# A change to a kernel

A Trainium2 kernel in Tile. Each change is traced through the code before it is run; then its result is given, and at the end why.

## The inputs

From the reference program:

~~~python
D_MODEL = 1024
BATCH = 1
SEQ = 256
DEPTH = 2
EPS = 1e-6
MIX_WIDTH = 512
N_BRANCH = 4
RET_HEADS = 4
RET_DK = MIX_WIDTH // RET_HEADS
RET_DV = MIX_WIDTH // RET_HEADS
RET_CHUNK = 128
ROPE_BASE = 10000.0
CONV_CH = MIX_WIDTH
CONV_WIDTH = 31
GMLP_CH = MIX_WIDTH
GMLP_GROUPS = 4
GMLP_GROUP_CH = GMLP_CH // GMLP_GROUPS
GMLP_CHUNK = 128
SWA_HEADS = 8
SWA_KV_HEADS = 2
SWA_GROUP = SWA_HEADS // SWA_KV_HEADS
SWA_HEAD_DIM = MIX_WIDTH // SWA_HEADS
SWA_WINDOW = 128
SWA_BLOCK = 128
REL_BUCKETS = 32
REL_MAX_DIST = 128
D_FF = ((8 * D_MODEL + 3 * 256 - 1) // (3 * 256)) * 256
RET_COLS = 4 * MIX_WIDTH
CONV_COLS = 2 * CONV_CH
GMLP_COLS = 2 * GMLP_CH
SWA_COLS = (SWA_HEADS + 2 * SWA_KV_HEADS) * SWA_HEAD_DIM
GATE_COLS = N_BRANCH * D_MODEL
IN_COLS = RET_COLS + CONV_COLS + GMLP_COLS + SWA_COLS + GATE_COLS
IN_SPLITS = [RET_COLS, RET_COLS + CONV_COLS, RET_COLS + CONV_COLS + GMLP_COLS,
             RET_COLS + CONV_COLS + GMLP_COLS + SWA_COLS]
~~~

The reference program's inputs, by name, type and shape:

~~~text
x: float32 [1, 256, 1024]
rel_bias: float32 [32, 8]
norm1_g: float32 [2, 1024]
w_in: float32 [2, 1024, 8960]
ret_gn_g: float32 [2, 512]
conv_w: float32 [2, 31, 1, 512]
conv_b: float32 [2, 512]
conv_ln_g: float32 [2, 512]
conv_ln_b: float32 [2, 512]
gmlp_ln_g: float32 [2, 512]
gmlp_ln_b: float32 [2, 512]
gmlp_ws: float32 [2, 4, 128, 128]
gmlp_bs: float32 [2, 4, 128]
swa_q_g: float32 [2, 64]
swa_k_g: float32 [2, 64]
swa_sinks: float32 [2, 8]
w_branch: float32 [2, 4, 512, 1024]
w_out: float32 [2, 1024, 1024]
norm2_g: float32 [2, 1024]
w_ffn_in: float32 [2, 1024, 5632]
w_ffn_out: float32 [2, 2816, 1024]
~~~

## The kernel

This version passes the check below. Parts that the changes do not touch are left out, as marked.

~~~python
import math
from contextlib import ExitStack
import concourse.bass as bass
import concourse.tile as tile
from concourse import mybir
from concourse._compat import with_exitstack
F32 = mybir.dt.float32
F32R = mybir.dt.float32r
AF = mybir.ActivationFunctionType
ALU = mybir.AluOpType
PSUM = bass.MemoryType.PSUM
DRAM = bass.MemoryType.DRAM
P = 128
D = 1024
T = 2
L = 2
W = 512
D_FF = 2816
TAPS = 31
EPS = 1e-6
NEG = -1e30
# ... lines 22 to 25 left out
FF_CHUNKS = (512, 512, 512, 512, 512, 256)
UNIT = 2048
C_QG, C_KG, C_CB, C_LG, C_LB, C_GB, C_SK, C_CW = 0, 1, 2, 6, 10, 14, 18, 26
NCOLS = C_CW + 4 * TAPS
K_COS, K_SIN, K_DEC, K_TRI = 0, 256, 512, 2048
NCONST = 2176
def unit_plan():
    plan = []
    def cols(mat, c0):
        plan.append((mat, 0, c0, 4, 512))
        plan.append((mat, 512, c0, 4, 512))
# ... lines 37 to 45 left out
    for n in range(2):
        cols("w_out", n * 512)
    def ff_in(j):
        for base in (0, D_FF):
            if FF_CHUNKS[j] == 512:
                cols("w_ffn_in", base + j * 512)
            else:
                plan.append(("w_ffn_in", 0, base + j * 512, 8, 256))
    def ff_out(j):
        for r in range(0, FF_CHUNKS[j], 256):
            plan.append(("w_ffn_out", j * 512 + r, 0, 2, 1024))
    ff_in(0)
    for j in range(1, len(FF_CHUNKS)):
        ff_in(j)
        ff_out(j - 1)
    ff_out(len(FF_CHUNKS) - 1)
    return plan
PLAN = unit_plan()
NU = len(PLAN)
class Kernel:
    def __init__(self, ctx, tc, a, out):
        self.tc, self.nc, self.a, self.out = tc, tc.nc, a, out
        pool = lambda name, **k: ctx.enter_context(tc.tile_pool(name=name, **k))
# ... lines 69 to 75 stand in the diff
        self.acc = pool("acc", bufs=4, space=PSUM)
        self.mid = pool("mid", bufs=4, space=PSUM)
        self.dr = pool("dr", bufs=1, space=DRAM)
        self.units = {}
        self.next_load = 0
    def load(self, i):
        nc = self.nc
        l, u = divmod(i, NU)
        _, _, _, kb, n = PLAN[u]
        raw = self.raw.tile([P, UNIT], F32, tag="raw", name="raw")
        nc.sync.dma_start(out=raw, in_=self.a["wu"][l, u])
        halves = []
        for s in range(2):
            h = self.hl.tile([P, UNIT // 2], F32R, tag="h", name="wh")
            lo = self.hl.tile([P, UNIT // 2], F32R, tag="l", name="wl")
            src = raw[:, s * 1024 : (s + 1) * 1024]
            nc.scalar.copy(h, src)
            nc.vector.tensor_tensor(out=lo, in0=src, in1=h.bitcast(F32), op=ALU.subtract)
            halves.append((h, lo))
        self.units[i] = (halves, kb, n)
    def ahead(self, upto):
        while self.next_load < min(upto, L * NU):
            with self.tc.high_priority(offset=HP):
                self.load(self.next_load)
            self.next_load += 1
    def take(self, n):
        i = self.pos
        self.pos += n
        self.ahead(self.pos + LOOK)
        return [self.units.pop(i + k) for k in range(n)]
    def mm(self, ps, act, k, unit, uk, n0, n, start, stop):
        nc = self.nc
        halves, kb, width = unit
        per = kb // 2
        h, lo = halves[uk // per]
        c = (uk % per) * width + n0
        hs, ls = h[:, c : c + n], lo[:, c : c + n]
        xh, xl = act[:, 0, k, :], act[:, 1, k, :]
        nc.tensor.matmul(ps, xh, hs, start=start, stop=False)
        nc.tensor.matmul(ps, xh, ls, start=False, stop=False)
        nc.tensor.matmul(ps, xl, hs, start=False, stop=stop)
    def cols(self, act, t, units, ps, k0=0, last=8):
        n = units[0][2]
        k = k0
        for u in units:
            for uk in range(u[1]):
                self.mm(ps[:, :n], act[t], k, u, uk, 0, n, k == 0, k == last - 1)
                k += 1
    def bank(self, pool=None, tag="mid"):
        return (pool or self.mid).tile([P, 512], F32, tag=tag, name=tag)
    def abank(self):
        return self.bank(self.acc, "acc")
    def work(self, name):
        return self.wk.tile([P, 512], F32, tag="wk", name=name)
    def small(self, name, n=10):
        return self.sm.tile([P, n], F32, tag="s" + str(n), name=name, bufs=1 if n == P else 3)
    def transpose4(self, src):
        ps = self.bank()
        for b in range(4):
            self.nc.tensor.transpose(ps[:, b * P : (b + 1) * P], src[:, b * P : (b + 1) * P], self.ident)
        return ps
    def split(self, dst, k0, src, scale):
        nc = self.nc
        h, lo = dst[:, 0, k0 : k0 + 4, :], dst[:, 1, k0 : k0 + 4, :]
        s = src.rearrange("p (k m) -> p k m", k=4)
        nc.scalar.activation(h, s, AF.Copy, scale=scale)
        if scale == 1.0:
            nc.vector.tensor_tensor(out=lo, in0=s, in1=h.bitcast(F32), op=ALU.subtract)
        else:
            nc.vector.scalar_tensor_tensor(
                out=lo, in0=s, scalar=scale, in1=h.bitcast(F32), op0=ALU.mult, op1=ALU.subtract
            )
    def rsqrt(self, out, v):
        n = v.shape[1]
        self.nc.gpsimd.tensor_tensor(out=out, in0=v, in1=self.nhalf[:, :n], op=ALU.pow)
    def act_tile(self, t):
# ... lines 152 to 161 stand in the diff
            nc.scalar.activation(
                hn[n], x[:, n * 512 : (n + 1) * 512], AF.Square, scale=1.0 / 32.0, accum_out=ms[:, n : n + 1]
            )
        nc.vector.tensor_scalar(
            out=ms[:, 2:3], in0=ms[:, 0:1], scalar1=ms[:, 1:2], scalar2=EPS, op0=ALU.add, op1=ALU.add
        )
        self.rsqrt(ms[:, 3:4], ms[:, 2:3])
        for n in range(2):
            s = slice(n * 512, (n + 1) * 512)
# ... lines 171 to 181 stand in the diff
        self.x = [cp.tile([P, D], F32, name=f"x{t}") for t in range(T)]
# ... lines 183 to 192 stand in the diff
        nc, cp, a = self.nc, self.cp, self.a
        c = cp.tile([P, NCONST], F32, name="const")
        self.const = c
# ... lines 196 to 234 stand in the diff
        jk = self.small("swsqk", 128)
        ms = self.small("swms")
        nc.scalar.activation(junk, psq, AF.Square, scale=0.125)
        nc.scalar.activation(jk, pskv[:, 0:P], AF.Square, scale=0.125)
        X = mybir.AxisListType.X
        nc.vector.tensor_reduce(out=ms[:, 0:8], in_=junk.rearrange("p (h d) -> p h d", d=64), axis=X, op=ALU.add)
        nc.vector.tensor_reduce(out=ms[:, 8:10], in_=jk.rearrange("p (h d) -> p h d", d=64), axis=X, op=ALU.add)
        nc.vector.tensor_scalar(out=ms, in0=ms, scalar1=EPS, scalar2=None, op0=ALU.add)
        rs = self.small("swrs")
        self.rsqrt(rs, ms)
        qn = self.work("swqn")
        kn = self.small("swkn", 128)
        nc.vector.tensor_tensor(
            out=qn.rearrange("p (j v d) -> p v j d", j=4, v=2),
            in0=psq.rearrange("p (v j d) -> p v j d", v=2, j=4),
            in1=rs[:, 0:8].rearrange("p (v j) -> p v j", v=2).unsqueeze(3).broadcast_to([P, 2, 4, 64]),
            op=ALU.mult,
        )
        nc.vector.tensor_tensor(
            out=kn.rearrange("p (v d) -> p v d", v=2),
            in0=pskv[:, 0:P].rearrange("p (v d) -> p v d", v=2),
            in1=rs[:, 8:10].unsqueeze(2).broadcast_to([P, 2, 64]),
# ... lines 257 to 262 stand in the diff
        qT = self.work("swqT")
        nc.scalar.copy(qT, pq)
        nc.vector.tensor_scalar(
            out=self.skT[:, t * P : (t + 1) * P], in0=pk[:, :P], scalar1=self.derived[:, 0:1], scalar2=None, op0=ALU.mult
        )
        self.sqT[t] = qT
    def swa_soft(self, t):
# ... lines 270 to 272 left out
        sc = self.b8.tile([P, 8, nk], F32, tag="b8", name="sc")
        mx = self.small("mx", 8)
        qT = self.sqT[t]
        for j0 in (0, 2):
            banks = [self.bank() for _ in range(2)]
# ... lines 278 to 284 left out
            for j in (j0, j0 + 1):
                for v in range(2):
                    h = 4 * v + j
                    nc.vector.tensor_tensor_reduce(
                        out=sc[:, h, :], in0=banks[v][:, (j - j0) * nk : (j - j0 + 1) * nk],
                        in1=self.bias[:, h, b0:256], scale=1.0, scalar=NEG,
                        op0=ALU.add, op1=ALU.max, accum_out=mx[:, h : h + 1],
                    )
        nm = self.small("nm", 8)
        sk = self.col[:, C_SK : C_SK + 8]
        nc.vector.tensor_tensor(out=mx, in0=mx, in1=sk, op=ALU.max)
        nc.vector.tensor_scalar(out=nm, in0=mx, scalar1=-1.0, scalar2=None, op0=ALU.mult)
        es = self.small("es", 8)
        nc.vector.tensor_tensor(out=es, in0=sk, in1=mx, op=ALU.subtract)
        nc.scalar.activation(es, es, AF.Exp)
        den = self.small("den", 8)
        for h in range(8):
            nc.scalar.activation(
                sc[:, h, :], sc[:, h, :], AF.Exp, bias=nm[:, h : h + 1], accum_out=den[:, h : h + 1]
            )
# ... lines 305 to 311 stand in the diff
            for h0 in (0, 4):
                ps = self.bank()
                for h in range(h0, h0 + 4):
                    nc.tensor.transpose(
# ... lines 316 to 321 stand in the diff
            for kb in range(t + 1):
                nc.tensor.matmul(
                    po[:, h * 64 : (h + 1) * 64], pT[:, kb, h, :], self.sv[:, kb, v * 64 : (v + 1) * 64],
                    start=(kb == 0), stop=(kb == t),
                )
        y = self.work("swy")
        nc.vector.tensor_tensor(
# ... lines 329 to 344 stand in the diff
        if k0 == 0:
            self.ca = self.cp.tile([P, 4, T * P], F32, tag="ca", name="ca")
            for c in range(4):
                nc.scalar.activation(
                    self.ca[:, c, :], self.uT[:, c, TAPS - 1 : TAPS - 1 + T * P], AF.Identity,
                    scale=w[:, c, TAPS - 1 : TAPS], bias=self.derived[:, 1 + c : 2 + c],
                )
        for k in range(k0, min(k1, TAPS - 1)):
            for c in range(4):
                nc.vector.scalar_tensor_tensor(
                    out=self.ca[:, c, :], in0=self.uT[:, c, k : k + T * P], scalar=w[:, c, k : k + 1],
                    in1=self.ca[:, c, :], op0=ALU.mult, op1=ALU.add,
                )
    def layer_stats(self, src, eps, groups=1):
        nc = self.nc
        st = self.small("bst", 6 * groups)
        mv = self.small("bmv", 2 * groups)
        n = src.shape[1] // groups
        for g in range(groups):
            nc.vector.bn_stats(out=st[:, 6 * g : 6 * g + 6], in_=src[:, g * n : (g + 1) * n])
            nc.vector.bn_aggr(out=mv[:, 2 * g : 2 * g + 2], in_=st[:, 6 * g : 6 * g + 6])
        mvv = mv.rearrange("p (g c) -> p g c", c=2)
        rs = self.small("rs", 2 * groups)
        nc.vector.tensor_scalar(out=rs[:, :groups], in0=mvv[:, :, 1], scalar1=eps, scalar2=None, op0=ALU.add)
        self.rsqrt(rs[:, groups:], rs[:, :groups])
        return mvv, rs[:, groups:]
    def normed(self, dst, src, mvv, rs, groups):
        nc = self.nc
        nb = self.small("nb", groups)
        nc.vector.scalar_tensor_tensor(
            out=nb, in0=mvv[:, :, 0], scalar=-1.0, in1=rs, op0=ALU.mult, op1=ALU.mult
        )
        n = src.shape[1] // groups
        for g in range(groups):
            nc.scalar.activation(
# ... lines 380 to 386 stand in the diff
            nc.tensor.transpose(ps[:, c * P : (c + 1) * P], self.ca[:, c, t * P : (t + 1) * P], self.ident)
# ... lines 388 to 393 stand in the diff
            s = slice(c * P, (c + 1) * P)
            nc.scalar.activation(
                z[:, s], ps2[:, s], AF.Identity,
                scale=self.col[:, C_LG + c : C_LG + c + 1], bias=self.col[:, C_LB + c : C_LB + c + 1],
# ... lines 398 to 405 stand in the diff
        r1, r2 = self.work("r1"), self.work("r2")
        v = ps.rearrange("p (h d) -> p h d", h=4)
        nc.vector.tensor_tensor(out=r1.rearrange("p (h d) -> p h d", h=4), in0=v, in1=cos, op=ALU.mult)
        r2v = r2.rearrange("p (h d) -> p h d", h=4)
        for half in range(2):
            o = half * 64
            s = sin[:, o : o + 64].unsqueeze(1).broadcast_to([P, 4, 64])
            nc.vector.tensor_tensor(
# ... lines 414 to 421 stand in the diff
        g = self.work("rg")
        nc.scalar.activation(th, ps, AF.Tanh, scale=0.5)
        nc.vector.scalar_tensor_tensor(out=g, in0=th, scalar=1.0, in1=ps, op0=ALU.add, op1=ALU.mult)
        nc.vector.tensor_tensor(out=g, in0=g, in1=self.rows[:, 0, :], op=ALU.mult)
        self.rg[t] = g
    def ret_scores(self):
        nc = self.nc
        qT, kT = self.rqk[:, 0], self.rqk[:, 1]
        self.rs = self.b8.tile([P, 4, 384], F32, tag="b8", name="rsc")
        for h in range(4):
            ps = self.bank()
            nc.tensor.matmul(ps[:, 0:256], kT[:, h, 0:P], qT[:, h, :], start=True, stop=True)
# ... lines 434 to 440 stand in the diff
            o = ps[:, h * P : (h + 1) * P]
            vs = slice(h * P, (h + 1) * P)
            if t == 0:
                nc.tensor.matmul(o, self.rs[:, h, 0:P], self.rv[0][:, vs], start=True, stop=True)
            else:
                nc.tensor.matmul(o, self.rs[:, h, P : 2 * P], self.rv[0][:, vs], start=True, stop=False)
                nc.tensor.matmul(o, self.rs[:, h, 2 * P : 3 * P], self.rv[1][:, vs], start=False, stop=True)
        mvv, rs = self.layer_stats(ps, EPS, 4)
# ... lines 449 to 455 stand in the diff
        nc.scalar.activation(s, ps, AF.Square, scale=math.sqrt(0.044715))
        nc.vector.scalar_tensor_tensor(out=s, in0=s, scalar=1.0, in1=ps, op0=ALU.add, op1=ALU.mult)
        nc.scalar.activation(s, s, AF.Tanh, scale=math.sqrt(2.0 / math.pi))
        nc.vector.scalar_tensor_tensor(out=z, in0=s, scalar=1.0, in1=ps, op0=ALU.add, op1=ALU.mult)
        return z
    def gm_v(self, t, ps):
        nc = self.nc
        v = self.gelu2(ps, "gv")
        mvv, rs = self.layer_stats(v, 4.0 * EPS)
        nc.vector.tensor_scalar(
            out=v, in0=v, scalar1=mvv[:, 0, 0:1], scalar2=rs[:, 0:1], op0=ALU.subtract, op1=ALU.mult
        )
# ... lines 468 to 474 stand in the diff
            s = slice(g * P, (g + 1) * P)
            nc.tensor.matmul(ps[:, s], self.ws[:, g, :], self.gv[t][:, s], start=True, stop=True)
        for g in range(4):
            s = slice(g * P, (g + 1) * P)
            nc.vector.scalar_tensor_tensor(
# ... lines 480 to 562 stand in the diff
            ps = self.chunk(hT)
            for t in range(T):
                th[t, n] = self.work("gth")
                self.nc.scalar.activation(th[t, n], ps[t], AF.Tanh, scale=0.5)
# ... lines 567 to 701 stand in the diff
def hybrid_trunk(ctx: ExitStack, tc: tile.TileContext, a, out):
    Kernel(ctx, tc, a, out).run()
def shape_constants():
    import numpy as np
# ... lines 706 to 720 left out
    tri = (idx[None, :] >= idx[:, None]).astype(np.float64)
    const = np.concatenate([cos2, sin2, dec.reshape(P, -1), tri], 1).astype(np.float32)
# ... lines 723 to 728 left out
    hot = ((np.arange(32)[:, None] == bucket[None, :]) & valid[None, :]).astype(np.float32)
    jmask = np.tile(np.where(valid, 0.0, NEG).astype(np.float32)[None], (8, 1))
    return const, hot, jmask, np.eye(P, dtype=np.float32)
def kernel(**inputs):
# ... lines 733 to 742 left out
        for u, (m, r0, c0, kb, n) in enumerate(PLAN):
            blk = mats[m][r0 : r0 + kb * P, c0 : c0 + n]
            wu[l, u] = blk.reshape(kb, P, n).transpose(1, 0, 2).reshape(P, UNIT)
    cols = np.empty((L, P, NCOLS), f32)
# ... lines 747 to 754 left out
    const, hot, jmask, ident = shape_constants()
# ... lines 756 to 774 left out
~~~

## The check

Each version is built for the chip and then run in the instruction-level simulator with its race detector on. The run must end, and the outputs must be finite and agree with the reference within bounds. A version can fail by a data race, a semaphore race, a deadlock, NaN or inf, wrong values, a read of memory that it has not written, or a refusal by the build. The simulator fills memory that was never written with NaN and refuses most reads of bytes that still belong to an earlier tile. Tile gives a tile its slot at its first write; tiles of one tag take their slots in the order in which the code first writes them, while other ready work may be reordered; a deadlock over slots is found when the kernel is built.

## Change 1, to the kernel above

~~~diff
--- before.py
+++ after.py
@@ -69,7 +69,7 @@
         self.cp = pool("cp", bufs=1)
         self.raw = pool("raw", bufs=2)
         self.hl = pool("hl", bufs=8)
-        self.wk = pool("wk", bufs=11)
+        self.wk = pool("wk", bufs=14)
         self.b8 = pool("b8", bufs=2)
         self.sm = pool("sm", bufs=4)
         self.yp = pool("yp", bufs=4)
@@ -152,10 +152,9 @@
         return self.cp.tile([P, 2, 8, P], F32R, tag=f"hT{t}", name=f"hT{t}")
     def y_tile(self):
         return self.yp.tile([P, 2, 4, P], F32R, tag="yT", name="yT")
-    def norm(self, t, g):
-        nc = self.nc
-        x = self.x[t]
-        hT = self.act_tile(t)
+    def norm(self, t):
+        nc = self.nc
+        x, g = self.x[t], self.ng
         ms = self.small("ms")
         hn = [self.work("hn") for _ in range(2)]
         for n in range(2):
@@ -171,11 +170,15 @@
             nc.vector.scalar_tensor_tensor(
                 out=hn[n], in0=x[:, s], scalar=ms[:, 3:4], in1=g[:, s], op0=ALU.mult, op1=ALU.mult
             )
-            self.split(hT, 4 * n, self.transpose4(hn[n]), 1.0)
-        return hT
+        def late():
+            hT = self.act_tile(t)
+            for n in range(2):
+                self.split(hT, 4 * n, self.transpose4(hn[n]), 1.0)
+            return hT
+        return late
     def load_norm(self, l, which):
         g = self.cp.tile([P, D], F32, tag="ng", name="ng")
-        self.nc.gpsimd.dma_start(out=g, in_=self.a["norms"][l, which : which + 1, :].broadcast_to([P, D]))
+        self.nc.sync.dma_start(out=g, in_=self.a["norms"][l, which : which + 1, :].broadcast_to([P, D]))
         return g
     def setup(self):
         nc, cp, a = self.nc, self.cp, self.a
@@ -183,10 +186,11 @@
         self.ident = cp.tile([P, P], F32, name="ident")
         self.nhalf = cp.tile([P, 10], F32, name="nhalf")
         nc.gpsimd.memset(self.nhalf, -0.5)
-        nc.scalar.dma_start(out=self.x[0], in_=a["x"][0:P])
+        nc.sync.dma_start(out=self.x[0], in_=a["x"][0:P])
+        nc.scalar.dma_start(out=self.ident, in_=a["ident"])
         self.ng = self.load_norm(0, 0)
-        nc.scalar.dma_start(out=self.ident, in_=a["ident"])
-        nc.scalar.dma_start(out=self.x[1], in_=a["x"][P : 2 * P])
+        self.ahead(1)
+        nc.sync.dma_start(out=self.x[1], in_=a["x"][P : 2 * P])
         self.uT = cp.tile([P, 4, TAPS - 1 + T * P], F32, name="uT")
         nc.gpsimd.memset(self.uT[:, :, : TAPS - 1], 0.0)
     def constants(self):
@@ -196,39 +200,40 @@
         rel = cp.tile([32, 8], F32, name="rel")
         hot = self.wk.tile([32, 384], F32, tag="wk", name="hot")
         jm = self.wk.tile([8, 384], F32, tag="wk", name="jm")
-        nc.gpsimd.dma_start(out=rel, in_=a["rel_bias"])
-        nc.gpsimd.dma_start(out=hot, in_=a["hot"])
-        nc.gpsimd.dma_start(out=jm, in_=a["jmask"])
+        nc.sync.dma_start(out=rel, in_=a["rel_bias"])
+        nc.sync.dma_start(out=hot, in_=a["hot"])
+        nc.sync.dma_start(out=jm, in_=a["jmask"])
         ps = self.bank()
         nc.tensor.matmul(ps[:8, :384], rel, hot, start=True, stop=True)
         r8 = self.wk.tile([8, 384], F32, tag="wk", name="r8")
         nc.vector.tensor_tensor(out=r8, in0=ps[:8, :384], in1=jm, op=ALU.add)
         rd = self.dr.tile([8, P, 384], F32, name="rd")
-        nc.gpsimd.dma_start(out=rd, in_=r8.unsqueeze(1).broadcast_to([8, P, 384]))
+        nc.sync.dma_start(out=rd, in_=r8.unsqueeze(1).broadcast_to([8, P, 384]))
         self.bias = cp.tile([P, 8, 256], F32, name="bias")
         skew = bass.AP(rd.tensor, rd.offset + 127, ap=[[383, P], [P * 384, 8], [1, 256]])
-        nc.gpsimd.dma_start(out=self.bias, in_=skew)
-        nc.gpsimd.dma_start(out=c, in_=a["const"])
+        nc.sync.dma_start(out=self.bias, in_=skew)
+        nc.sync.dma_start(out=c, in_=a["const"])
     def layer_constants(self, l):
         nc, cp, a = self.nc, self.cp, self.a
         self.col = cp.tile([P, NCOLS], F32, tag="col", name="col")
-        nc.gpsimd.dma_start(out=self.col, in_=a["cols"][l])
+        nc.sync.dma_start(out=self.col, in_=a["cols"][l])
         self.derived = cp.tile([P, 5], F32, tag="derived", name="derived")
-        nc.vector.scalar_tensor_tensor(
-            out=self.derived[:, 0:1], in0=self.col[:, C_QG : C_QG + 1], scalar=0.125,
-            in1=self.col[:, C_KG : C_KG + 1], op0=ALU.mult, op1=ALU.mult,
+        qk = self.derived[:, 0:1]
+        nc.gpsimd.tensor_scalar(
+            out=qk, in0=self.col[:, C_QG : C_QG + 1], scalar1=0.125, scalar2=None, op0=ALU.mult
         )
-        nc.vector.tensor_scalar(
+        nc.gpsimd.tensor_tensor(out=qk, in0=qk, in1=self.col[:, C_KG : C_KG + 1], op=ALU.mult)
+        nc.gpsimd.tensor_scalar(
             out=self.derived[:, 1:5], in0=self.col[:, C_CB : C_CB + 4], scalar1=2.0, scalar2=None, op0=ALU.mult
         )
     def layer_rows(self, l):
         nc, cp, a = self.nc, self.cp, self.a
         self.rows = cp.tile([P, 3, W], F32, tag="rows", name="rows")
-        nc.gpsimd.dma_start(out=self.rows, in_=a["rows"][l : l + 1].broadcast_to([P, 3, W]))
+        nc.sync.dma_start(out=self.rows, in_=a["rows"][l : l + 1].broadcast_to([P, 3, W]))
         self.ws = cp.tile([P, 4, P], F32, tag="ws", name="ws")
-        nc.gpsimd.dma_start(out=self.ws, in_=a["wsT"][l])
+        nc.sync.dma_start(out=self.ws, in_=a["wsT"][l])
         tri = self.const[:, K_TRI : K_TRI + P].unsqueeze(1).broadcast_to([P, 4, P])
-        nc.vector.tensor_tensor(out=self.ws, in0=self.ws, in1=tri, op=ALU.mult)
+        nc.gpsimd.tensor_tensor(out=self.ws, in0=self.ws, in1=tri, op=ALU.mult)
     def swa_qk(self, t, psq, pskv):
         nc = self.nc
         junk = self.work("swsq")
@@ -257,6 +262,9 @@
             op=ALU.mult,
         )
         nc.scalar.copy(self.sv[:, t, :], pskv[:, P : 2 * P])
+        return qn, kn
+    def swa_qkT(self, t, qn, kn):
+        nc = self.nc
         pq = self.transpose4(qn)
         pk = self.bank()
         nc.tensor.transpose(pk[:, :P], kn, self.ident)
@@ -305,7 +313,7 @@
         nc.vector.tensor_tensor(out=den, in0=den, in1=es, op=ALU.add)
         nc.vector.reciprocal(den, den)
         return sc, den
-    def swa_out(self, t, sc, den, dst):
+    def swa_pT(self, t, sc):
         nc = self.nc
         pT = self.b8.tile([P, t + 1, 8, P], F32, tag="b8", name="pT")
         for kb in range(t + 1):
@@ -316,6 +324,9 @@
                         ps[:, (h - h0) * P : (h - h0 + 1) * P], sc[:, h, kb * P : (kb + 1) * P], self.ident
                     )
                 nc.scalar.copy(pT[:, kb, h0 : h0 + 4, :], ps.rearrange("p (h m) -> p h m", h=4))
+        return pT
+    def swa_pv(self, t, pT, den):
+        nc = self.nc
         po = self.bank()
         for h in range(8):
             v = h // 4
@@ -329,16 +340,18 @@
             out=y.rearrange("p (h d) -> p h d", h=8), in0=po.rearrange("p (h d) -> p h d", h=8),
             in1=den.unsqueeze(2).broadcast_to([P, 8, 64]), op=ALU.mult,
         )
-        self.split(dst, 0, self.transpose4(y), 1.0)
-    def conv_in(self, t, psa, psg):
+        return y
+    def conv_gate(self, psa, psg):
         nc = self.nc
         th = self.work("cvth")
         nc.scalar.activation(th, psg, AF.Tanh, scale=0.5)
         u = self.work("cvu")
         nc.vector.scalar_tensor_tensor(out=u, in0=th, scalar=1.0, in1=psa, op0=ALU.add, op1=ALU.mult)
+        return u
+    def conv_uT(self, t, u):
         ps = self.transpose4(u)
         o = TAPS - 1 + t * P
-        nc.scalar.copy(self.uT[:, :, o : o + P], ps.rearrange("p (c m) -> p c m", c=4))
+        self.nc.scalar.copy(self.uT[:, :, o : o + P], ps.rearrange("p (c m) -> p c m", c=4))
     def conv_taps(self, k0, k1):
         nc = self.nc
         w = self.col[:, C_CW : C_CW + 4 * TAPS].rearrange("p (c k) -> p c k", c=4)
@@ -380,7 +393,7 @@
                 dst[:, g * n : (g + 1) * n], src[:, g * n : (g + 1) * n], AF.Identity,
                 scale=rs[:, g : g + 1], bias=nb[:, g : g + 1],
             )
-    def conv_out(self, t, dst):
+    def conv_norm(self, t):
         nc = self.nc
         ps = self.bank()
         for c in range(4):
@@ -388,6 +401,9 @@
         mvv, rs = self.layer_stats(ps, 4.0 * EPS)
         cn = self.work("cvn")
         self.normed(cn, ps, mvv, rs, 1)
+        return cn
+    def conv_act(self, t, cn):
+        nc = self.nc
         ps2 = self.transpose4(cn)
         z, th = self.work("cvz"), self.work("cvt")
         for c in range(4):
@@ -398,8 +414,8 @@
             )
         nc.scalar.activation(th, z, AF.Tanh, scale=0.5)
         nc.vector.scalar_tensor_tensor(out=z, in0=th, scalar=1.0, in1=z, op0=ALU.add, op1=ALU.mult)
-        self.split(dst, 0, z, 0.5)
-    def rotary(self, t, ps, dst):
+        self.emit_y(1, t, z, 0.5)
+    def rotary(self, t, ps):
         nc = self.nc
         cos = self.const[:, K_COS + t * P : K_COS + (t + 1) * P].unsqueeze(1).broadcast_to([P, 4, P])
         sin = self.const[:, K_SIN + t * P : K_SIN + (t + 1) * P]
@@ -414,8 +430,7 @@
                 out=r2v[:, :, o : o + 64], in0=v[:, :, 64 - o : 128 - o], in1=s, op=ALU.mult
             )
         nc.vector.tensor_tensor(out=r1, in0=r1, in1=r2, op=ALU.add)
-        pt = self.transpose4(r1)
-        nc.scalar.copy(dst[:, :, t * P : (t + 1) * P], pt.rearrange("p (h m) -> p h m", h=4))
+        return r1
     def ret_gate(self, t, ps):
         nc = self.nc
         th = self.work("rth")
@@ -434,7 +449,7 @@
             nc.tensor.matmul(ps[:, 256:384], kT[:, h, P : 2 * P], qT[:, h, P : 2 * P], start=True, stop=True)
             d = self.const[:, K_DEC + 384 * h : K_DEC + 384 * (h + 1)]
             nc.vector.tensor_tensor(out=self.rs[:, h, :], in0=ps[:, :384], in1=d, op=ALU.mult)
-    def ret_out(self, t, dst):
+    def ret_out(self, t):
         nc = self.nc
         ps = self.bank()
         for h in range(4):
@@ -449,7 +464,7 @@
         y = self.work("ry")
         self.normed(y, ps, mvv, rs, 4)
         nc.vector.tensor_tensor(out=y, in0=y, in1=self.rg[t], op=ALU.mult)
-        self.split(dst, 0, self.transpose4(y), 0.5)
+        return y
     def gelu2(self, ps, name):
         nc = self.nc
         s, z = self.work(name + "s"), self.work(name)
@@ -468,7 +483,7 @@
         nc.vector.tensor_tensor(out=v, in0=v, in1=self.rows[:, 1, :], op=ALU.mult)
         nc.vector.tensor_tensor(out=v, in0=v, in1=self.rows[:, 2, :], op=ALU.add)
         self.gv[t] = v
-    def gm_out(self, t, u, dst):
+    def gm_out(self, t, u):
         nc = self.nc
         ps = self.bank()
         for g in range(4):
@@ -480,83 +495,124 @@
                 out=u[:, s], in0=ps[:, s], scalar=self.col[:, C_GB + g : C_GB + g + 1], in1=u[:, s],
                 op0=ALU.add, op1=ALU.mult,
             )
-        self.split(dst, 0, self.transpose4(u), 0.5)
     def chunk(self, act, pool=None):
         units = self.take(2)
         ps = [self.abank() for _ in range(T)]
         for i, u in enumerate(units):
             for t in range(T):
                 self.cols(act, t, [u], ps[t], 4 * i)
+            self.tick()
         return ps
-    def mixers(self, l, hT):
-        nc = self.nc
-        Y = {}
-        self.layer_constants(l)
+    def spawn(self, gen):
+        if next(gen, DONE) is not DONE:
+            self.tasks.append(gen)
+        return gen
+    def tick(self):
+        self.tasks = [g for g in self.tasks if next(g, DONE) is not DONE]
+    def finish(self, gen):
+        for _ in gen:
+            pass
+    def swa_task(self, t, psq, pskv):
+        qk = self.swa_qk(t, psq, pskv)
+        yield
+        self.swa_qkT(t, *qk)
+        yield
+        yield
+        sc, den = self.swa_soft(t)
+        yield
+        yield
+        pT = self.swa_pT(t, sc)
+        yield
+        y = self.swa_pv(t, pT, den)
+        yield
+        self.emit_y(3, t, self.transpose4(y), 1.0)
+    def emit_y(self, b, t, src, scale):
+        self.Y[b, t] = self.y_tile()
+        self.split(self.Y[b, t], 0, src, scale)
+    def conv_task(self, pa, pg):
+        us = [self.conv_gate(pa[t], pg[t]) for t in range(T)]
+        yield
+        for t in range(T):
+            self.conv_uT(t, us[t])
+        yield
+        k = 0
+        per = TAP_PLAN
+        for n in per:
+            self.conv_taps(k, k + n)
+            k += n
+            yield
+        cn = [self.conv_norm(t) for t in range(T)]
+        yield
+        for t in range(T):
+            self.conv_act(t, cn[t])
+    def rot_task(self, ps, i):
+        rs = [self.rotary(t, ps[t]) for t in range(T)]
+        yield
+        for t in range(T):
+            pt = self.transpose4(rs[t])
+            self.nc.scalar.copy(self.rqk[:, i, :, t * P : (t + 1) * P], pt.rearrange("p (h m) -> p h m", h=4))
+    def ret_task(self, pg):
+        for t in range(T):
+            self.ret_gate(t, pg[t])
+        yield
+        self.ret_scores()
+        yield
+        ys = [self.ret_out(t) for t in range(T)]
+        yield
+        for t in range(T):
+            self.emit_y(0, t, self.transpose4(ys[t]), 0.5)
+    def gm_task(self, pu):
+        us = [self.gelu2(pu[t], "gu") for t in range(T)]
+        yield
+        for t in range(T):
+            self.gm_out(t, us[t])
+        yield
+        for t in range(T):
+            self.emit_y(2, t, self.transpose4(us[t]), 0.5)
+    def columns(self, l, h0, h1_late):
+        nc = self.nc
+        self.Y, tasks = {}, {}
         uq = self.take(2)
         ukv = self.take(1)
         self.sv = self.cp.tile([P, T, P], F32, tag="sv", name="sv")
         self.skT = self.cp.tile([P, T * P], F32, tag="skT", name="skT")
         self.sqT = {}
+        hT = [h0]
         for t in range(T):
             psq, pskv = self.abank(), self.abank()
             self.cols(hT, t, uq, psq)
+            if t == 0:
+                hT.append(h1_late())
             self.cols(hT, t, ukv, pskv)
-            self.swa_qk(t, psq, pskv)
+            tasks[3, t] = self.spawn(self.swa_task(t, psq, pskv))
+            if l == 0 and t == 0:
+                self.layer_constants(0)
         if l == 0:
             self.constants()
-        self.layer_rows(l)
-        Y[3] = [self.y_tile() for _ in range(T)]
         pa = self.chunk(hT)
-        s0 = self.swa_soft(0)
+        if l == 0:
+            self.layer_rows(0)
         pg = self.chunk(hT)
-        for t in range(T):
-            self.conv_in(t, pa[t], pg[t])
-        self.swa_out(0, *s0, Y[3][0])
-        s1 = self.swa_soft(1)
+        tasks[1] = self.spawn(self.conv_task(pa, pg))
+        pq = self.chunk(hT)
         self.rqk = self.b8.tile([P, 2, 4, T * P], F32, tag="b8", name="rqk")
-        pq = self.chunk(hT)
-        for t in range(T):
-            self.rotary(t, pq[t], self.rqk[:, 0])
-        self.swa_out(1, *s1, Y[3][1])
+        tq = self.spawn(self.rot_task(pq, 0))
         pk = self.chunk(hT)
-        for t in range(T):
-            self.rotary(t, pk[t], self.rqk[:, 1])
-        self.conv_taps(0, 4)
+        tk = self.spawn(self.rot_task(pk, 1))
         pv = self.chunk(hT)
         self.rv, self.rg, self.gv = {}, {}, {}
         for t in range(T):
             self.rv[t] = self.work("rv")
             nc.scalar.copy(self.rv[t], pv[t])
-        self.ret_scores()
         pg = self.chunk(hT)
-        for t in range(T):
-            self.ret_gate(t, pg[t])
-        Y[0] = [self.y_tile() for _ in range(T)]
-        for t in range(T):
-            self.ret_out(t, Y[0][t])
-        self.conv_taps(4, 8)
+        tasks[0] = self.spawn(self.ret_task(pg))
         pv = self.chunk(hT)
         for t in range(T):
             self.gm_v(t, pv[t])
-        self.conv_taps(8, 14)
         pu = self.chunk(hT)
-        gu = [self.gelu2(pu[t], "gu") for t in range(T)]
-        self.conv_taps(14, 18)
-        yield Y
-        Y[2] = [self.y_tile() for _ in range(T)]
-        for t in range(T):
-            self.gm_out(t, gu[t], Y[2][t])
-        self.conv_taps(18, 22)
-        yield
-        self.conv_taps(22, 26)
-        yield
-        self.conv_taps(26, 30)
-        yield
-        Y[1] = [self.y_tile() for _ in range(T)]
-        for t in range(T):
-            self.conv_out(t, Y[1][t])
-        while True:
-            yield
+        tasks[2] = self.spawn(self.gm_task(pu))
+        need = {3: [tasks[3, 0], tasks[3, 1]], 0: [tasks[0]], 2: [tasks[2]], 1: [tasks[1]]}
+        return hT, need
     def gates(self, hT):
         th = {}
         for n in range(2):
@@ -567,135 +623,173 @@
         return th
     def branch_evac(self, i, t, n, ps, th):
         nc = self.nc
-        m = self.mix[t][:, n * 512 : (n + 1) * 512]
+        m = self.mix[:, t, n * 512 : (n + 1) * 512]
         if i == 0:
             nc.vector.scalar_tensor_tensor(out=m, in0=th, scalar=1.0, in1=ps, op0=ALU.add, op1=ALU.mult)
         else:
             nc.vector.scalar_tensor_tensor(out=th, in0=th, scalar=1.0, in1=ps, op0=ALU.add, op1=ALU.mult)
             nc.vector.tensor_tensor(out=m, in0=m, in1=th, op=ALU.add)
-    def branch(self, i, Y, th):
+    def branch(self, i, b, th):
         units = self.take(2)
         last = i == 3
         order = [(t, n) for t in range(T) for n in range(2)] if last else [(t, n) for n in range(2) for t in range(T)]
-        for t, n in order:
+        for s, (t, n) in enumerate(order):
             ps = self.abank()
             for k in range(4):
-                self.mm(ps, Y[t], k, units[n], k, 0, 512, k == 0, k == 3)
+                self.mm(ps, self.Y[b, t], k, units[n], k, 0, 512, k == 0, k == 3)
             self.branch_evac(i, t, n, ps, th[t, n])
-    def ffn(self, hT):
-        nc = self.nc
-        accs = {}
-        acts = {}
-        def evac(j, t, pg, pu):
+            if s % 2 == 1:
+                self.tick()
+            if last and s == 2:
+                self.mixT(0)
+    def mixT(self, t):
+        m = self.act_tile(t)
+        for n in range(2):
+            self.split(m, 4 * n, self.transpose4(self.mix[:, t, n * 512 : (n + 1) * 512]), 0.5)
+        self.mT[t] = m
+    def residual(self, t, n, ps):
+        xs = self.x[t][:, n * 512 : (n + 1) * 512]
+        self.nc.vector.tensor_tensor(out=xs, in0=xs, in1=ps, op=ALU.add)
+    def project(self):
+        units = [self.take(2) for _ in range(2)]
+        late = []
+        for t in range(T):
+            for n in range(2):
+                ps = self.abank()
+                self.cols(self.mT, t, units[n], ps)
+                if t == 0 and n == 0:
+                    self.mixT(1)
+                self.residual(t, n, ps)
+                if t == 1 and n == 0:
+                    h0 = late[0]()
+            late.append(self.norm(t))
+        return h0, late[1]
+    def ffn(self, l, h0, h1_late):
+        nc = self.nc
+        accs, acts = {}, {}
+        last = len(FF_CHUNKS) - 1
+        hT = [h0, None]
+        def gate(j, pg):
             n = FF_CHUNKS[j]
             th = self.work("fth")
             nc.scalar.activation(th[:, :n], pg[:, :n], AF.Tanh, scale=0.5)
             nc.vector.scalar_tensor_tensor(
                 out=th[:, :n], in0=th[:, :n], scalar=1.0, in1=pg[:, :n], op0=ALU.add, op1=ALU.mult
             )
+            return th
+        def up(j, th, pu):
+            n = FF_CHUNKS[j]
             nc.vector.tensor_tensor(out=th[:, :n], in0=th[:, :n], in1=pu[:, :n], op=ALU.mult)
-            return th
-        def to_act(j, t, s):
+        def to_act(j, s):
             kb = FF_CHUNKS[j] // P
-            y = self.y_tile()
-            ps = self.bank()
-            for b in range(kb):
-                nc.tensor.transpose(ps[:, b * P : (b + 1) * P], s[:, b * P : (b + 1) * P], self.ident)
-            h, lo = y[:, 0, :kb, :], y[:, 1, :kb, :]
-            src = ps[:, : kb * P].rearrange("p (k m) -> p k m", k=kb)
-            nc.scalar.activation(h, src, AF.Copy, scale=0.5)
-            nc.vector.scalar_tensor_tensor(
-                out=lo, in0=src, scalar=0.5, in1=h.bitcast(F32), op0=ALU.mult, op1=ALU.subtract
-            )
-            return y
-        def ff_in(j):
+            acts[j] = []
+            for t in range(T):
+                y = self.y_tile()
+                ps = self.bank()
+                for b in range(kb):
+                    nc.tensor.transpose(ps[:, b * P : (b + 1) * P], s[t][:, b * P : (b + 1) * P], self.ident)
+                h, lo = y[:, 0, :kb, :], y[:, 1, :kb, :]
+                src = ps[:, : kb * P].rearrange("p (k m) -> p k m", k=kb)
+                nc.scalar.activation(h, src, AF.Copy, scale=0.5)
+                nc.vector.scalar_tensor_tensor(
+                    out=lo, in0=src, scalar=0.5, in1=h.bitcast(F32), op0=ALU.mult, op1=ALU.subtract
+                )
+                acts[j].append(y)
+        def out_mm(j, units, ts):
+            for i, u in enumerate(units):
+                for t in ts:
+                    for n in range(2):
+                        if (t, n) not in accs:
+                            accs[t, n] = self.abank()
+                        for uk in range(2):
+                            self.mm(
+                                accs[t, n], acts[j][t], 2 * i + uk, u, uk, n * 512, 512,
+                                j == 0 and i == 0 and uk == 0,
+                                j == last and i == len(units) - 1 and uk == 1,
+                            )
+        prev = None
+        for j in range(last + 1):
             kb = 2 if FF_CHUNKS[j] == 512 else 1
             pg = [self.bank() for _ in range(T)]
-            pu = [self.bank() for _ in range(T)]
+            s = [None] * T
             if j == 0:
                 ug, uu = self.take(kb), self.take(kb)
+                pu = [None] * T
                 for t in range(T):
                     self.cols(hT, t, ug, pg[t])
+                    s[t] = gate(j, pg[t])
+                    if t == 0:
+                        hT[1] = h1_late()
+                    pu[t] = self.bank()
                     self.cols(hT, t, uu, pu[t])
+                    up(j, s[t], pu[t])
             else:
-                for ps in (pg, pu):
-                    k = 0
-                    for u in self.take(kb):
-                        for t in range(T):
-                            self.cols(hT, t, [u], ps[t], k)
-                        k += u[1]
-            ss = [evac(j, t, pg[t], pu[t]) for t in range(T)]
-            return lambda: [to_act(j, t, ss[t]) for t in range(T)]
-        last = len(FF_CHUNKS) - 1
-        def ff_out(js, order):
-            units = {j: self.take(FF_CHUNKS[j] // 256) for j in js}
-            for ts in order:
-                for j in js:
-                    for i, u in enumerate(units[j]):
-                        for t in ts:
-                            for n in range(2):
-                                if (t, n) not in accs:
-                                    accs[t, n] = self.abank()
-                                for uk in range(2):
-                                    self.mm(
-                                        accs[t, n], acts[j][t], 2 * i + uk, u, uk, n * 512, 512,
-                                        j == 0 and i == 0 and uk == 0,
-                                        j == last and i == len(units[j]) - 1 and uk == 1,
-                                    )
-                if last in js:
-                    for t in ts:
-                        yield t, [accs[t, n] for n in range(2)]
-        pend = ff_in(0)
-        for j in range(1, last + 1):
-            nxt = ff_in(j)
-            acts[j - 1] = pend()
-            pend = nxt
-            if j < last:
-                list(ff_out([j - 1], [(0, 1)]))
-        acts[last] = pend()
-        yield from ff_out([last - 1, last], [(0,), (1,)])
+                k = 0
+                for i, u in enumerate(self.take(kb)):
+                    for t in range(T):
+                        self.cols(hT, t, [u], pg[t], k)
+                    k += u[1]
+                    if i == 0:
+                        to_act(j - 1, prev)
+                s = [gate(j, pg[t]) for t in range(T)]
+                pu = [self.bank() for _ in range(T)]
+                k = 0
+                for u in self.take(kb):
+                    for t in range(T):
+                        self.cols(hT, t, [u], pu[t], k)
+                    k += u[1]
+                for t in range(T):
+                    up(j, s[t], pu[t])
+                if j < last:
+                    out_mm(j - 1, self.take(FF_CHUNKS[j - 1] // 256), (0, 1))
+            prev = s
+            if j == 2 and l + 1 < L:
+                self.ng = self.load_norm(l + 1, 0)
+                self.layer_constants(l + 1)
+                self.layer_rows(l + 1)
+        ua, ub = self.take(FF_CHUNKS[last - 1] // 256), self.take(FF_CHUNKS[last] // 256)
+        out_mm(last - 1, ua, (0,))
+        to_act(last, prev)
+        out_mm(last, ub, (0,))
+        late = []
+        def close(t):
+            for n in range(2):
+                self.residual(t, n, accs[t, n])
+                if l == L - 1:
+                    nc.sync.dma_start(
+                        out=self.out[t * P : (t + 1) * P, n * 512 : (n + 1) * 512],
+                        in_=self.x[t][:, n * 512 : (n + 1) * 512],
+                    )
+            if l + 1 < L:
+                late.append(self.norm(t))
+        close(0)
+        out_mm(last - 1, ua, (1,))
+        h0 = late[0]() if late else None
+        out_mm(last, ub, (1,))
+        close(1)
+        return h0, late[1] if late else None
     def run(self):
-        nc = self.nc
         self.pos = 0
+        self.tasks = []
+        self.mT = {}
         self.setup()
         self.ahead(LOOK)
-        hT = [self.norm(t, self.ng) for t in range(T)]
+        h0 = self.norm(0)()
+        h1 = self.norm(1)
         for l in range(L):
-            mx = self.mixers(l, hT)
-            Y = next(mx)
-            self.mix = [self.cp.tile([P, D], F32, tag=f"mix{t}", name=f"mix{t}") for t in range(T)]
+            hT, need = self.columns(l, h0, h1)
             self.ng = self.load_norm(l, 1)
             for i, b in enumerate(BRANCHES):
                 th = self.gates(hT)
-                next(mx)
-                self.branch(i, Y[b], th)
-            mT = []
-            for t in range(T):
-                m = self.act_tile(t)
-                for n in range(2):
-                    self.split(m, 4 * n, self.transpose4(self.mix[t][:, n * 512 : (n + 1) * 512]), 0.5)
-                mT.append(m)
-            units = [self.take(2) for _ in range(2)]
-            hT = []
-            for t in range(T):
-                for n in range(2):
-                    ps = self.abank()
-                    self.cols(mT, t, units[n], ps)
-                    xs = self.x[t][:, n * 512 : (n + 1) * 512]
-                    nc.vector.tensor_tensor(out=xs, in0=xs, in1=ps, op=ALU.add)
-                hT.append(self.norm(t, self.ng))
-            h2 = hT
-            if l + 1 < L:
-                self.ng = self.load_norm(l + 1, 0)
-            hT = []
-            for t, accs in self.ffn(h2):
-                for n in range(2):
-                    xs = self.x[t][:, n * 512 : (n + 1) * 512]
-                    nc.vector.tensor_tensor(out=xs, in0=xs, in1=accs[n], op=ALU.add)
-                    if l == L - 1:
-                        nc.sync.dma_start(out=self.out[t * P : (t + 1) * P, n * 512 : (n + 1) * 512], in_=xs)
-                if l + 1 < L:
-                    hT.append(self.norm(t, self.ng))
+                for g in need[b]:
+                    self.finish(g)
+                if i == 0:
+                    self.mix = self.b8.tile([P, T, D], F32, tag="b8", name="mix")
+                self.branch(i, b, th)
+            h0, h1 = self.project()
+            h0, h1 = self.ffn(l, h0, h1)
+DONE = object()
+TAP_PLAN = (1,) * 20 + (2,) * 5
 LOOK = 4
 HP = 0
 @with_exitstack
~~~

### Trace

1. The diff, hunk by hunk.
   - `wk` goes from 11 to 14 slots of 2 KiB.
   - `norm` splits into a vector part and `late()`, which allocates `hT{t}`.
   - Setup, constant, column and row loads move from the gpsimd and scalar queues to `nc.sync`. `derived` and `ws` arithmetic moves to gpsimd.
   - `swa_qk` ends early and returns `qn, kn`. `swa_qkT` does the transposes.
   - `swa_out`, `conv_in`, `conv_out`, `rotary`, `ret_out` and `gm_out` are cut in the same way.
   - `mixers` becomes `columns` plus generator tasks advanced by `tick()` in `chunk`.
   - `mix` moves from `cp` to tag `b8` as `[P, T, D]`.
   - `branch`, `mixT`, `project`, `ffn` and `run` are reordered. The next layer's constants load at `j == 2`.

2. Space. `wk` grows by 3 × 2 KiB = 6 KiB. Two `mix` tiles of 4 KiB leave `cp`, and the new `mix` is 2 × 1024 × 4 = 8 KiB, equal to `rqk`. The net change is -2 KiB, so this closes.

3. New gpsimd operands. `qk`, `col`, `ws` and `tri` are all SBUF. The Trainium skill's GPSIMD page forbids only PSUM, and each core handles its own 16 partitions, so the in-place `qk` multiply crosses no core. Legal.

4. Do constants arrive before use? `layer_constants(0)` follows the first spawn, and that spawn runs only `swa_qk`, which does not read `derived`. `swa_qkT` reads it at tick 1. `self.bias` is written in `constants()` before `swa_soft` at tick 3. `rows` is written after `pa` and first read in `ret_gate`. Names are in order.

5. The `hT` slots, one per tag. `mixT(0)` comes after the last `gates`. `late[0]()` in `project` comes at `t == 1, n == 0`, after both reads of `mT[0]`. In `ffn`, `hT[1] = h1_late()` precedes `t == 1`. Every reader of the older tile precedes the new write in code.

6. FFN units. The plan gives in(0), then in(j), out(j-1), and finally out(5). The takes are 2+2, then kb, kb and out(j-1) for j < 5, then `ua` for 4 and `ub` for 5. The order matches. At most four units are held (`project`), which is 8 `h` tiles for 8 slots.

7. Tag `b8`, two slots. Tick 3 writes `sc0` and `sc1`. Tick 5 wants `pT0` while both are held: does it block? Readers of `sc0` are two groups of transposes into two mid banks. They can run before the copies, so `sc0` is released and `pT0` enters. `pT1` then needs `sc1` released: kb 0..1 × h0 0,4 is four groups, and mid has exactly 4 banks. All four can be filled without a copy, `sc1` is free, and `pT1` enters. Tight, yet there is no cycle. `rqk` at tick 7 follows `swa_pv(0)` at tick 6.

8. Tag `s128`. `small` uses `bufs=1 if n == P`, so `self.small("swsqk", 128)` and `self.small("swkn", 128)` share a single slot. Formerly `swa_qk` held `kn`'s last reader, `nc.tensor.transpose(pk[:, :P], kn, self.ident)`, in the same call. Now that line sits in `swa_qkT`, reached only by `tick()`, and `tick()` is first called in `self.chunk(hT)` for `pa`, after both `t` iterations and, for l = 0, after `constants()`.
   - spawn t = 0: `jk0` written and released; `kn0` written, slot held.
   - spawn t = 1: `nc.scalar.activation(jk, pskv[:, 0:P], ...)` writes `jk1`, which needs the slot of `kn0`.
   - `constants()`: `hot`, `jm`, `ps`, `r8`.
   - tick 1: `swa_qkT(0)` transposes `kn0`.

9. Can the tick-1 transpose be pulled forward to release the slot? Its data are ready: `kn0` and `ident`. Its output `pk` is a `mid` tile, though. The `mid` first writes in code order are `ps` of `constants()`, then `pq0`, then `pk0`. So `pk0` must follow `nc.tensor.matmul(ps[:8, :384], rel, hot, ...)`.

10. Can that matmul go first? It reads `hot`, a tile of tag `wk`. Near here `wk` first writes in code order are `swsq0`, `swqn0`, `swsq1`, `swqn1`, `hot`, `jm`, `r8`. The 14 slots are not the limit; the order is. `hot` must follow `swqn1`.

11. Can `swqn1` be written first? It multiplies `psq` by `rs[:, 0:8]`, with `self.rsqrt(rs, ms)` over all 10 columns. `ms[:, 8:10]` is the reduction of `jk1`. So `swqn1` waits for `jk1`, and `jk1` waits for the slot that `kn0` holds.

12. The loop in one line: `jk1` ← release of `kn0` ← transpose into `pk0` ← (mid order) `ps` of `constants()` ← `hot` ← (wk order) `swqn1` ← `rs1` ← `jk1`. It is closed in layer 0. Free mid banks and free `wk` slots do not help, since the first-write order is kept within a tag. In layer 1 `constants()` is absent, and `pk0` can be written ahead of `jk1`; the loop exists only at l = 0.

13. Sync queue. The store to `rd` waits for `r8`, and weight loads stand after it in code. That is only code order, and its producers' units are loaded earlier. No separate cycle is seen. `BRANCHES`, in the omitted lines, only orders the branches.

14. Weighing. Values, names, space and the `b8` sequence hold up. The ring of step 12 depends on no timing and is met in the first layer while the kernel is scheduled, before any run. The forecast is a slot deadlock found by the build, with `swsqk` of t = 1 unable to take the single `s128` slot.

Verdict before the run: it deadlocks (chance of passing: 8 in 100).

### Result

The version deadlocked.

~~~text
DeadlockException: Deadlock detected!
Tile swsqk_338 (needed by I-341, InstActivation from kernel.py::243) is waiting for a slot of tag 's128' of pool 'sm' (bufs=1); all of that tag's slots are held by swkn_277.
Tile acc_483 (needed by I-485, InstMatmult from kernel.py::114) is waiting for a slot of tag 'acc' (without tag= or offset=, a tile's tag is its name) of pool 'acc' (bufs=4); all of that tag's slots are held by acc_287, acc_288, acc_388, acc_389.
Tile ng_3303 (needed by I-3304, InstDMACopy from kernel.py::181) is waiting for a slot of tag 'ng' (without tag= or offset=, a tile's tag is its name) of pool 'cp' (bufs=1); all of that tag's slots are held by ng_1380.
Tile col_3305 (needed by I-3306, InstDMACopy from kernel.py::219) is waiting for a slot of tag 'col' (without tag= or offset=, a tile's tag is its name) of pool 'cp' (bufs=1); all of that tag's slots are held by col_281.
Tile rows_3311 (needed by I-3312, InstDMACopy from kernel.py::232) is waiting for a slot of tag 'rows' (without tag= or offset=, a tile's tag is its name) of pool 'cp' (bufs=1); all of that tag's slots are held by rows_458.
Tile ws_3313 (needed by I-3314, InstDMACopy from kernel.py::234) is waiting for a slot of tag 'ws' (without tag= or offset=, a tile's tag is its name) of pool 'cp' (bufs=1); all of that tag's slots are held by ws_460.
Tile wh_465 (needed by I-467, InstTensorCopy from kernel.py::92) is waiting for a slot of tag 'h' of pool 'hl' (bufs=8); all of that tag's slots are held by wh_181, wh_185, wh_191, wh_195, wh_370, wh_374, wh_380, wh_384.
Tile raw_619 (needed by I-620, InstDMACopy from kernel.py::86) is waiting for a slot of tag 'raw' (without tag= or offset=, a tile's tag is its name) of pool 'raw' (bufs=2); all of that tag's slots are held by raw_463, raw_473.
If the tiles on a line above must be live at the same time, raise bufs= for their tag or give some of them another tag.
  line 865, in kernel: with tile.TileContext(nc) as tc:
~~~

## Trying a fix

Steps 8 to 12 name this ring: swsqk_338 waits for tag s128 (bufs=1), held by swkn_277. The slot cap in small() must rise to two. The same slip sits in tag s8: den of t=0 now stays live through swa_soft(1), so three slots fall one short.

~~~diff
--- before.py
+++ after.py
@@ -129,5 +129,5 @@
         return self.wk.tile([P, 512], F32, tag="wk", name=name)
     def small(self, name, n=10):
-        return self.sm.tile([P, n], F32, tag="s" + str(n), name=name, bufs=1 if n == P else 3)
+        return self.sm.tile([P, n], F32, tag="s" + str(n), name=name, bufs=2 if n == P else 4)
     def transpose4(self, src):
         ps = self.bank()
~~~

With kn0 in one s128 slot, jk1 and then kn1 pass through the other. In s8, den0, mx1, nm1 and es1 fill four slots, and den1 follows once mx1 is released. The extra slots take 512 bytes plus a few hundred padded ones, under the 2 KiB the change freed. The risk left is the tight exchange of sc for pT in b8 with four mid banks, or a race in the moved loads. Chance of passing: 77 in 100.

The patched version passed the check.

The run confirms that the patched version passes; it was not run on a chip. The patch cures the `s128` fault and keeps the whole change, for 512 bytes and a few small slots. That three `s8` slots "fall one short" was followed from the code, across left-out lines of `swa_soft`, and no run tested that part alone, so it is not proven.

## Why change 1 failed

The case is decided by the rule the check states: tiles of one tag are first written in code order, so a reader that first writes its output tile cannot be pulled ahead of the first write of a tile that stands before it in that tag. In the first kernel the transpose of `kn` stood inside `swa_qk`, ahead of t = 1 and of `constants()`, so one slot was enough.

On a chip. The build stops while the instructions are being ordered, so no program exists and nothing reaches a chip.

The trace in hindsight. The forecast was right, by the true cause. Step 8 decided it, and steps 9 to 11 supply the ring, which no line of the message spells out but which agrees with it: neither `mid` nor `wk` is listed as out of slots.

Step 1 is false in "Setup, constant, column and row loads move from the gpsimd and scalar queues to `nc.sync`": the `ident` load stays on `nc.scalar`.

The pass of the patched version, which takes under 1 KiB more than the failing one, settles the space of step 2, the `b8` order of step 7 and the sync queue of step 13. The trace did not count tag `s8`, whose `den` of t = 0 now outlives `swa_soft(1)`. Step 12's claim that layer 1 alone is free of the ring was not run. Step 13 left `BRANCHES` to unprinted lines.

To carry over. When a function is cut so that a tile's last reader runs in a later task, count the tiles of its tag, other names and the tile itself included, that are live together at any point before that reader. If they exceed `bufs`, follow the first-write order of the reader's own output tag to see whether it can run early.
